# A change to a kernel

A Trainium2 kernel in raw Bass. Each change is traced through the code before it is run; then its result is given, and at the end why.

## The inputs

From the reference program:

~~~python
D_MODEL = 1024
BATCH = 1
SEQ = 1024
DEPTH = 2
DEC_BATCH = 8
DEC_SEQ = 1
PAST_LEN = 4096
PAGE_SIZE = 128
N_MIXERS = 2
N_CONV_LAYERS = (DEPTH + 1) // 2
N_ATTN_LAYERS = DEPTH // 2
CONV_WIDTH = 3
N_HEADS = 8
QK_NOPE_DIM = 128
QK_ROPE_DIM = 64
V_HEAD_DIM = 128
Q_LORA_RANK = 384
KV_LORA_RANK = 256
D_FF = 2816
ROPE_THETA = 10000.0
RMS_EPS = 1e-6
Q_BLOCK = 128
N_MOD = 6
ATTN_SCALE = (QK_NOPE_DIM + QK_ROPE_DIM) ** -0.5
kernel_name = 'hybrid_shortconv_mla_convffn_step'
~~~

The reference program's inputs, by name, type and shape:

~~~text
x_prompt: float32 [1, 1024, 1024]
x_sample: float32 [8, 1, 1024]
cache_kv_latent: float32 [1, 320, 128, 256]
cache_k_rope: float32 [1, 320, 128, 64]
state_mixconv: float32 [1, 8, 2, 1024]
state_ffnconv: float32 [2, 8, 2, 2816]
page_table: int32 [8, 32]
c_prompt: float32 [1, 1024]
c_sample: float32 [8, 1024]
mod_w: float32 [2, 1024, 6144]
mod_b: float32 [2, 6144]
norm_mix_pre: float32 [2, 1024]
norm_mix_post: float32 [2, 1024]
norm_ffn_pre: float32 [2, 1024]
norm_ffn_post: float32 [2, 1024]
sc_w_in: float32 [1, 1024, 3072]
sc_conv_w: float32 [1, 3, 1024]
sc_w_out: float32 [1, 1024, 1024]
mla_w_qa: float32 [1, 1024, 384]
mla_qa_norm: float32 [1, 384]
mla_w_qb: float32 [1, 384, 1536]
mla_w_kva: float32 [1, 1024, 320]
mla_kv_norm: float32 [1, 256]
mla_w_kvb: float32 [1, 256, 2048]
mla_w_o: float32 [1, 1024, 1024]
ffn_w_in: float32 [2, 1024, 5632]
ffn_conv_w: float32 [2, 3, 2816]
ffn_conv_b: float32 [2, 2816]
ffn_w_out: float32 [2, 2816, 1024]
~~~

## The kernel

This version passes the check below. Parts that the changes do not touch are left out, as marked.

~~~python
from contextlib import ExitStack, contextmanager
import numpy as np
import concourse.bass as bass
from concourse import mybir
F32 = mybir.dt.float32
F32R = mybir.dt.float32r
BF16 = mybir.dt.bfloat16
I32 = mybir.dt.int32
ALU = mybir.AluOpType
ACT = mybir.ActivationFunctionType
AX = mybir.AxisListType
P = 128
D = 1024
KD = D // P
TP = 1024
NS = 8
T = TP + NS
KT_TOK = TP // P
F = 2816
KF = F // P
UC, NU = T // 3, 3
PL = TP - (NU - 1) * UC
RB = UC // 4
H = 8
DN, DR, DV = 128, 64, 128
# ... lines 26 to 30 left out
EPS = 1e-6
SCALE = float(DN + DR) ** -0.5
NEG = -1e30
# ... lines 34 to 40 stand in the diff
    def __init__(self, slot, done, before, kt, loads):
        self.slot, self.done, self.before, self.kt, self.loads = slot, done, before, kt, loads
def block_plan():
    last, loads = [0] * 9, [0] * 9
    blocks, first = [], {}
    def add(stage, slots, kts, dmas=None):
        first[stage] = len(blocks)
        for n, (s, kt) in enumerate(zip(slots, kts)):
            loads[s] += 16 * (dmas[n] if dmas else 1)
            blocks.append(Block(s, len(blocks) + 1, last[s], kt, loads[s]))
            last[s] = len(blocks)
    resident = [5, 6, 7, 8, 0, 1, 2, 3]
    after = [4, 5] + [n % 5 for n in range(2 * KF - 2 + NU * KD * len(PARTS22))]
# ... lines 54 to 63 left out
class Tally:
    def __init__(self, n=0):
        self.n, self.loops = n, []
    def __call__(self, more=0):
        value = self.n + more
        for i, per in self.loops:
            value = i * per + value
        return value
    def add(self, k=1):
        self.n += k
def wait(eng, sem, value):
    if isinstance(value, int) and value <= 0:
        return
    eng.wait_ge(sem, value)
@contextmanager
def loop(eng, trips, per):
    entry = {t: t.n for t in per}
    with eng.Fori(0, trips) as i:
        for t, k in per.items():
            t.loops.append((i, k))
        yield i
    for t, k in per.items():
        assert t.n - entry[t] == k, (t.n - entry[t], k)
        t.n += (trips - 1) * k
        t.loops.pop()
def build(nc, ins, outs):
# ... lines 90 to 98 left out
        at = room[0]
# ... lines 100 to 102 left out
    def at(name, shape, off, dt=F32):
        assert name not in names
        names.add(name)
        return nc.alloc_sbuf_tensor_at(name, shape, dt, offset=off, align_bytes=8)
    T4, U4 = T * 4, UC * 4
    WB = KD * P * 4
    A_H = arena(2 * KD * T4)
    A_U = arena(38528)
    A_W = arena(4 * 2 * WB)
    A_A = arena(2 * KF * U4)
    A_C = arena(11136)
    A_S = arena(2752)
    assert room[0] <= nc.sbuf_usable_end, (room[0], nc.sbuf_usable_end)
    A_M, A_MW, A_MA = A_U, A_U + KD * T4, A_U + KD * T4 + 9 * WB
    xT = at("xT", [P, KD, T], A_U)
# ... lines 118 to 133 left out
    off = A_U + 2 * KD * U4 + 2 * WB
# ... lines 135 to 138 left out
    def small(name, shape, dt=F32):
        n = int(np.prod(shape[1:])) * (2 if dt == BF16 else 4)
        off = c0[0]
        c0[0] += (n + 31) // 32 * 32
        assert c0[0] <= A_S, name
        return at(name, shape, off, dt)
    modv = small("modv", [P, 2 * MODS * KD, MLANES])
    vec = small("vec", [P, 4, P])
    ident = small("ident", [P, P])
# ... lines 148 to 150 left out
    prev_mix = small("prev_mix", [P, KD, NS])
    prev_ffn = small("prev_ffn", [P, 2, KF, NS])
    sqx = [small("sqx0", [P, UC]), at("sqx1", [P, UC], A_S)]
    ss_x = at("ss_x", [P, UC], A_S + U4)
    tmp_s = small("tmp_s", [P, KD, NS])
    root_t = small("root_t", [P, 3, 4 * NU])
# ... lines 157 to 187 stand in the diff
    qn_hi = at("qn_hi", [P, KQ, T], A_M + KQ * T4, F32R)
    sqm = [at(f"sqm{i}", [P, T], A_M + (2 * KQ + i) * T4) for i in range(2)]
    kvbV = at("kvbV", [P, KC, H, DV], A_M + 2 * KQ * T4)
    kno = at("kno", [P, H, TP], A_M)
    v_sb = at("v_sb", [P, H, KT_TOK, DV], A_H)
    qno = at("qno", [P, H, T], A_H + KT_TOK * D * 4)
    assert KT_TOK * D * 4 + H * T4 <= 2 * KD * T4
    wn_hi = at("wn_hi", [P, KQ, H, DN], A_MW, F32R)
    off = slots_at[1]
# ... lines 197 to 203 left out
    off = A_MW
# ... lines 205 to 216 left out
    off = A_A + KQ * H * (DN + DR) * 4
    assert A_A - A_MA + KQ * H * (DN + DR) * 4 + 3 * T4 <= H * T4
    rsm = at("rsm", [P, T], off)
    off = A_MA
# ... lines 221 to 230 left out
    off = A_S
# ... lines 232 to 250 left out
    off = A_MW + KC * KTB + KTB // 2
# ... lines 252 to 255 left out
    off = kT_at[1] + KC * KTB + KTB // 2
# ... lines 257 to 263 left out
    off = (off + 31) // 32 * 32
# ... lines 265 to 267 left out
    with ExitStack() as ctx:
        ps = ctx.enter_context(nc.psum_tensor("ps", [P, 8, 512], F32))
        def bank(b):
            return ps[:, b, :]
        def upset(s):
            return ps[:, 3 * s:3 * s + NU, 0:UC]
        rs, stat_b = ps[:, 2, 0:UC], ps[0:RB, 2, UC:UC + 4]
        def chunked(ap):
            return ap.rearrange("p (c n) -> p c n", c=NU)
        def sem(name):
# ... lines 278 to 289 stand in the diff
        a_e, mul_done, conv_done, act_done = sem("a_e"), sem("mul_done"), sem("conv_done"), sem("act_done")
        g_ready, g_out = sem("g_ready"), [sem("g_out0"), sem("g_out1")]
# ... lines 292 to 295 left out
        so_added, sx_ready, sx_added = sem("so_added"), sem("sx_ready"), sem("sx_added")
        stat_ready, var_ready, root_ready = sem("stat_ready"), sem("var_ready"), sem("root_ready")
        inv_ready, rs_ready, invm_ready, rsm_ready = sem("inv_ready"), sem("rs_ready"), sem("invm_ready"), sem("rsm_ready")
        xc_in, t_done, x_new, x_out = sem("xc_in"), sem("t_done"), sem("x_new"), sem("x_out")
        u_ready, hh_ready, h_ready = sem("u_ready"), sem("hh_ready"), sem("h_ready")
# ... lines 301 to 341 left out
        def up_cols(c):
            return slice(c * UC, (c + 1) * UC)
        def ring(j):
            return bank(3 + j % 5)
        def kt_part(m, j):
# ... lines 347 to 352 stand in the diff
        AL0 = {"so": 0, "d0": 2, "op": 8, "d1": 11}
        def parts_of(d):
# ... lines 355 to 407 left out
        def _(sp):
            def load(n, src):
                k = blocks[n]
                wait(sp, w_done, k.before)
# ... lines 412 to 419 stand in the diff
            vrows(0, 123, kv_norm.rearrange("l (m p) -> (l m) p", p=P))
            for n, v in enumerate((n_mix_pre, n_mix_post, n_ffn_pre, n_ffn_post)):
                vrows(1, 16 * n, v.rearrange("l (m p) -> (l m) p", p=P))
            vrows(1, 64, ffn_conv_b.rearrange("l (m p) -> (l m) p", p=P))
            for l in range(2):
# ... lines 425 to 441 stand in the diff
                if d % 2 == 0:
                    for m in range(KD):
                        load(n + m, src[:, :, m * P:(m + 1) * P])
# ... lines 445 to 450 left out
            def load_ffn(l):
                n = first[f"f{l}"]
                for f in range(KF):
# ... lines 454 to 456 left out
            for f in range(KD):
# ... lines 458 to 466 stand in the diff
            for m in range(KC):
                load(n1 + m, block_cols(w_kva, m * P))
            src = w_kva.rearrange("(k p) m -> p k m", p=P)
            k = blocks[n1 + 2]
            wait(sp, w_done, k.before)
# ... lines 472 to 475 left out
            sp.wait_ge(h_ready, 3 * NU)
            sp.dma_start(wq_raw[:].rearrange("p k h n -> p k (h n)"), w_qb.rearrange("(k p) m -> p k m", p=P)
                         ).then_inc(wq_in, 16)
            for g in range(2):
                sp.dma_start(tabC[g * DR:(g + 1) * DR, :], rope_tab[0:DR, :]).then_inc(tab_in, 16)
                sp.dma_start(tabS[g * DR:g * DR + DR // 2, :], rope_tab[DR + DR // 2:P, :]).then_inc(tab_in, 16)
                sp.dma_start(tabS[g * DR + DR // 2:(g + 1) * DR, :], rope_tab[DR:DR + DR // 2, :]).then_inc(tab_in, 16)
# ... lines 483 to 485 left out
            sp.wait_ge(qn_r, NU)
# ... lines 487 to 508 left out
        def _(pool):
# ... lines 510 to 554 left out
            def down_moves(d):
# ... lines 556 to 566 left out
                pool.wait_ge(h_ready, NU * (d + 1) + 1)
# ... lines 568 to 572 left out
                store_x(d, 1)
# ... lines 574 to 580 stand in the diff
            load_act(0, 0)
            load_act(0, 1)
            store_tail(D, mix_p, mix_s[:, 1, :], 2)
# ... lines 584 to 637 left out
            for c in range(NU):
                for t0, n in y_tiles(c):
                    pool.wait_ge(yt_ea, yt + 1)
                    pool.wait_ge(yt_ed, yt + 1)
                    dst = y_sample if t0 == PL and c == NU - 1 else y_prompt[c * UC + t0:c * UC + t0 + n, :]
# ... lines 643 to 653 left out
            pool.wait_ge(state_out, 16 * 3)
# ... lines 655 to 657 left out
        def _(act):
            split = [0]
            def hi_to(n):
                while split[0] <= min(n, len(blocks) - 1):
                    k = blocks[split[0]]
                    act.wait_ge(raw_ready[k.slot], k.loads)
                    act.activation(w_hi[k.slot][:, 0:k.kt, :], w_raw[k.slot][:, 0:k.kt, :], ACT.Copy
                                   ).then_inc(hi_ready, 1)
                    split[0] += 1
# ... lines 667 to 692 stand in the diff
            def square_x(j, m, src, tiles):
                wait(act, x_new, KD * j + m + 1 - KD * NU if j >= NU else 0)
                wait(act, sx_added, 7 * j + max(1, m - 2) if m >= 2 else 7 * j - 1 + m)
                act.activation(tiles[m % 2][:], src[:, m, :], ACT.Square).then_inc(sx_ready, 1)
            def h_round(j, m, u, b):
                c = j % NU
                act.wait_ge(u_ready, KD * j + m + 1)
                if m == 0 and c == NU - 1:
                    act.activation(h_hi[:, :, TP:T], u[:, :, PL:UC], ACT.Copy)
                n = UC if c < NU - 1 else PL
                act.activation(h_hi[:, m, c * UC:c * UC + n], u[:, m, 0:n], ACT.Identity, bias=b[:, m, 0:1]
# ... lines 704 to 717 stand in the diff
                v, n = o_ready(d, c, m)
                act.wait_ge(v, n)
                i = KD * c + m
                if i == 0 and d != 2:
                    stage = ("sc", "f0", None, "f1")[d]
                    act.wait_ge(tail_out, 32 * (d + 1 if d < 2 else 3))
                    for u in range(2):
                        act.wait_ge(g_out[u], 8 * (UP0[stage] + (KF if d else KD)))
# ... lines 726 to 728 left out
                wait(act, so_added, k + max(1, m - 2) if m >= 2 else k - 1 + m)
# ... lines 730 to 732 left out
            def act_hi_group(d, i):
                c, k0, k1 = groups_of(d)[i]
                g = AL0[DOWN[d]] + i
                hi, _, raw = act_at(d, c, k0, k1)
# ... lines 737 to 740 left out
            def down8(d):
# ... lines 742 to 744 left out
                B = mod(l, 3)
# ... lines 746 to 790 left out
            def down22(d):
# ... lines 792 to 795 left out
                B = mod(1, 0)
# ... lines 797 to 842 left out
            def gate_hi(stage, f, dst):
                act.wait_ge(g_ready, UP0[stage] + f + 1)
                act.activation(dst[:, f, :], g_sb[f % 2][:, 0:UC], ACT.Copy).then_inc(gh_ready, 1)
            def conv_in(stage, f, n, parity):
                k = blocks[n]
                act.wait_ge(w_done, k.done)
                wait(act, conv_done, UP0[stage] + f)
                act.activation(chunked(a_sb[:, 2:2 + T]), upset(parity), ACT.Copy).then_inc(a_e, 1)
            hi_to(2)
            for f in range(KD):
                b = first["sc"] + 3 * f
                hi_to(b + 4)
                if f == 0:
# ... lines 856 to 863 stand in the diff
                act.preload_act_table(ACT.Silu)
                stage, n0 = f"f{l}", first[f"f{l}"]
                for f in range(KF):
                    b = n0 + 2 * f
                    hi_to(b + 3)
# ... lines 869 to 878 left out
            def square_root_m(n, k):
                act.wait_ge(varm_ready, n)
                act.activation(t_root[:, 0:k], t_var[:, 0:k], ACT.Sqrt).then_inc(rootm_ready, 1)
# ... lines 882 to 937 left out
            def vk_out(j, dst):
                act.wait_ge(vk_mm, j + 1)
                src = ring(j) if len(dst.shape) == 2 else ring(j).rearrange("p (h n) -> p h n", n=DV)
# ... lines 941 to 1022 left out
            act.activation(ovs[:], bank(0)[:, 0:H * NS].rearrange("p (h b) -> p h b", h=H), ACT.Copy).then_inc(ov_e, 1)
# ... lines 1024 to 1027 left out
        def _(dve):
            steps = Tally()
            split = [0]
            def step(ins):
                ins.then_inc(dve_step, 1)
                steps.add()
            def settle():
                dve.wait_ge(dve_step, steps())
            def lo_to(n):
                while split[0] <= min(n, len(blocks) - 1):
                    k = blocks[split[0]]
                    dve.wait_ge(hi_ready, k.done)
                    dve.tensor_tensor(w_lo[k.slot][:, 0:k.kt, :], w_raw[k.slot][:, 0:k.kt, :],
                                      w_hi[k.slot][:, 0:k.kt, :].bitcast(F32), ALU.subtract
                                      ).then_inc(w_ready, 1)
# ... lines 1043 to 1090 stand in the diff
                step(dve.tensor_tensor(w, dst, v, ALU.mult))
# ... lines 1092 to 1098 stand in the diff
                dve.wait_ge(root_ready, q)
                newton(4, inv_ready)
            def rs_in(q):
                dve.wait_ge(rs_ready, q)
            def add_squares(n, m, dst, tiles, sem_):
                wait(dve, sem_, n + m - 1)
                dve.tensor_tensor(dst[:], (tiles[0] if m == 1 else dst)[:], tiles[m % 2][:], ALU.add).then_inc(sem_, 1)
            def add_x(j, m, tiles):
                dve.wait_ge(sx_ready, KD * j + m + 1)
                add_squares(7 * j, m, ss_x, tiles, sx_added)
            def add_o(d, c, m):
# ... lines 1110 to 1128 stand in the diff
            def h_low(j, u, B, ms):
                c = j % NU
                n = UC if c < NU - 1 else PL
                for m in ms:
# ... lines 1133 to 1138 left out
                    if m == KD - 1:
                        ins.then_inc(h_ready, 1)
# ... lines 1141 to 1149 left out
            def scale_tiles(d, c, G, ms):
                n = UC if c < NU - 1 else PL
                t = 24 * d + KD * c
                for m in ms:
                    dve.scalar_tensor_tensor(o_sb[:, m, 0:n], o_sb[:, m, 0:n], G[:, m, 0:1], rs[:, 0:n],
                                             ALU.mult, ALU.mult).then_inc(t_done, 1)
                dve.wait_ge(xc_in, 16 * (NU * d + c + 1))
# ... lines 1157 to 1169 stand in the diff
            def act_lo_group(d, i):
                c, k0, k1 = groups_of(d)[i]
# ... lines 1172 to 1178 left out
            def down8(d, kt, t0):
                b, l, j0 = first[DOWN[d]], d // 2, NU * (d + 1)
                G, A, B = mod(l, 2), mod(l, 4), mod(l, 3)
# ... lines 1182 to 1236 left out
            def down22(d, t0):
# ... lines 1238 to 1240 left out
                G, A, B = mod(l, 5), mod(1, 1), mod(1, 0)
# ... lines 1242 to 1315 left out
            def gate(stage, f, n, parity):
                k = blocks[n]
                dve.wait_ge(w_done, k.done)
                wait(dve, g_out[f % 2], 8 * UP0[stage] + 16 * (f // 2))
                dve.tensor_tensor(chunked(g_sb[f % 2][:]), chunked(y_sb[:]), upset(parity), ALU.mult).then_inc(g_ready, 1)
# ... lines 1321 to 1324 left out
            def conv_start(h):
                dve.wait_ge(h_ready, h)
# ... lines 1327 to 1331 left out
            for f in range(KD):
                b = first["sc"] + 3 * f
                if f:
                    gate("sc", f - 1, b - 1, 1 - f % 2)
# ... lines 1336 to 1341 stand in the diff
                dve.tensor_tensor(chunked(a_sb[:, 2:2 + T]), chunked(a_sb[:, 2:2 + T]), upset(1 - f % 2), ALU.mult
                                  ).then_inc(mul_done, 1)
                lo_to(b + 5)
# ... lines 1345 to 1350 stand in the diff
            dve.sem_inc(tail_ready, 1)
            gate_low("sc", KD - 1, act8_hi, act8_lo)
            down8(0, KD, 0)
            def up(l):
                stage, n0 = f"f{l}", first[f"f{l}"]
                conv_start(NU * (2 * l + 2))
                for f in range(KF):
                    b = n0 + 2 * f
                    if f:
                        dve.wait_ge(act_done, l * KF + f)
# ... lines 1361 to 1367 left out
                dve.wait_ge(act_done, l * KF + KF)
                gate(stage, KF - 1, first[f"d{l}"] - 1, 1)
                dve.wait_ge(g_ready, UP0[stage] + KF)
# ... lines 1371 to 1542 left out
            dve.sem_inc(cmb_dve, 1)
# ... lines 1544 to 1549 left out
            dve.sem_inc(cmb_dve, 1)
# ... lines 1551 to 1557 left out
        def _(pe):
# ... lines 1559 to 1626 stand in the diff
                                    skip_group_check=True)
                return ins
            def spread(out, k0):
                for t in range(4):
# ... lines 1631 to 1636 stand in the diff
                token_sums(stat_b, ss_x).then_inc(stat_ready, 1)
            def stat_o(q, d, c):
                pe.wait_ge(so_added, 7 * (NU * d + c + 1))
                wait(pe, var_ready, q - 1)
                token_sums(stat_b, ss_o).then_inc(stat_ready, 1)
            def spread_x(q, d, c):
                pe.wait_ge(inv_ready, q)
                pe.wait_ge(t_done, 24 * d + KD * (c + 1))
                spread(rs, 0).then_inc(rs_ready, 1)
            def spread_o(q, d, c):
                pe.wait_ge(inv_ready, q)
                if d < 3 or c == 0:
                    pe.wait_ge(u_ready, KD * (NU * (d + 1) + c))
                else:
                    pe.wait_ge(t_done, 24 * d + KD * c)
# ... lines 1652 to 1662 stand in the diff
                    pe.matmul(o, w_hi[k.slot][:, t, :], h_hi[:, t, up_cols(c)], start=t == 0, stop=False)
                    pe.matmul(o, w_hi[k.slot][:, t, :], h_lo[:, t, up_cols(c)], start=False, stop=False)
                    ins = pe.matmul(o, w_lo[k.slot][:, t, :], h_hi[:, t, up_cols(c)], start=False, stop=t == KD - 1)
# ... lines 1666 to 1675 left out
            def out_tile(d, c, m, between):
# ... lines 1677 to 1681 left out
                for n, (k0, k1) in enumerate(parts):
# ... lines 1683 to 1691 left out
                    hi, lo, _ = act_at(d, c, k0, k1)
# ... lines 1693 to 1747 left out
            def ahead(d, a, v):
                h = NU * (d + 1)
                pe.wait_ge(h_ready, h + 2)
                wait(pe, o_e, 24 * d + 16 + 4)
# ... lines 1752 to 1757 left out
                pe.wait_ge(h_ready, h + 3)
# ... lines 1759 to 1761 left out
            for c in range(NU):
# ... lines 1763 to 1778 stand in the diff
                ahead(2 * l, b, b + 1)
                for f in range(1, KF):
# ... lines 1781 to 1790 left out
            def spread_m(n):
# ... lines 1792 to 1795 left out
                else:
                    pe.wait_ge(lat_r, 1)
                    wait(pe, qn_t, n - 3)
# ... lines 1799 to 1913 left out
            def scores(n):
# ... lines 1915 to 1922 left out
                for b in range(i // 4 + 1):
# ... lines 1924 to 1926 left out
                    if b == i // 4:
                        pe.matmul(out[:, k1 - P:k1], ident_b[:], mask_b[:], start=False, stop=False,
                                  skip_group_check=True)
# ... lines 1930 to 1977 left out
            def decode_scores(m):
# ... lines 1979 to 1984 left out
                for k in range(KC):
                    for g in range(4):
                        pe.matmul(rows(g), qlat[:, k, b, :], kT[z][k][:, g * 512:(g + 1) * 512], start=k == 0, stop=False,
                                  skip_group_check=True)
# ... lines 1989 to 2036 left out
            for k in range(KC):
                o = bank(3)[:, k * NS * H:(k + 1) * NS * H]
                pe.matmul(o, lat_row[:, k * P:(k + 1) * P], e_diag[:].rearrange("p b h -> p (b h)"), start=True, stop=False,
                          skip_group_check=True)
# ... lines 2041 to 2063 left out
def rope_table():
    half = DR // 2
# ... lines 2066 to 2070 left out
def kernel(**inputs):
# ... lines 2072 to 2074 left out
    arrays, ins, outs = {}, [], []
    for name in _INS:
# ... lines 2077 to 2082 left out
        ins.append(nc.dram_tensor(f"in_{name}", a.shape, mybir.dt.from_np(a.dtype), kind="ExternalInput").ap())
    arrays["in_rope"] = rope_table()
    ins.append(nc.dram_tensor("in_rope", (P, T), F32, kind="ExternalInput").ap())
    for name, shape in _OUTS:
        outs.append(nc.dram_tensor(f"out_{name}", shape, F32, kind="ExternalOutput").ap())
# ... lines 2088 to 2090 left out
~~~

## The check

Each version is built for the chip and then run in the instruction-level simulator with its race detector on. The run must end, and the outputs must be finite and agree with the reference within bounds. A version can fail by a data race, a semaphore race, a deadlock, NaN or inf, wrong values, a read of memory that it has not written, or a refusal by the build. The simulator fills memory that was never written with NaN and refuses most reads of bytes that still belong to an earlier tile.

## Change 1, to the kernel above

~~~diff
--- before.py
+++ after.py
@@ -34,7 +34,8 @@
 TAIL = 2 + NS
 MODS = 6
 MLANES = 1 + NS
-MB = 512
+MH = 3 * D
+MG = MH // 8
 PARTS8 = [(0, 8)]
 PARTS22 = [(0, 8), (8, 16), (16, 22)]
 class Block:
@@ -157,31 +158,35 @@
     t_var, t_root, t_inv = root_t[0:RB, 0, :], root_t[0:RB, 1, :], root_t[0:RB, 2, :]
     rows16 = small("rows16", [P, 2 * NS], I32)
     part8 = small("part8", [P, 1], I32)
+    csT = small("csT", [P, KD, MLANES])
     VA, VB = vec[:, 0, :], vec[:, 1, :]
     v_modb, v_scw, v_qan, v_kvn = VA[:, 0:96], VA[:, 96:120], VA[:, 120:123], VA[:, 123:125]
     v_norm = VB[:, 0:64]
     v_cb = VB[:, 64:108]
     x_in = at("x_in", [P, KT_TOK, D], A_H)
-    mod_raw = [at(f"mod_raw{b}", [P, KD, MB], A_H + KT_TOK * D * 4 + b * KD * MB * 4) for b in range(2)]
-    off = A_A
+    mod_raw = [at(f"mod_raw{b}", [P, MH], o + i * MH * 4)
+               for b, (o, i) in enumerate(((A_W, 0), (A_W, 1), (A_H + KT_TOK * D * 4, 0), (A_H + KT_TOK * D * 4, 1)))]
+    mod_late = [at(f"mod_late{b}", [P, MH], A_A + 2 * KD * U4 + b * MH * 4) for b in range(3)]
+    u8 = at("u8", [P, KD, UC], A_A)
+    sqs = [at(f"sqs{i}", [P, UC], A_A + KD * U4 + i * U4) for i in range(2)]
+    off = A_A + KD * U4 + 2 * U4
     xs_in = at("xs_in", [NS, D], off); off += D * 4
     c_in = at("c_in", [MLANES, D], off); off += D * 4
     packs = at("packs", [P, 4, P], off); off += 4 * P * 4
     mix_in = at("mix_in", [2 * NS, D], off); off += D * 4
     ffn_in = at("ffn_in", [2 * NS, 2, F], off); off += 2 * F * 4
     csil = at("csil", [MLANES, D], off); off += D * 4
-    csT = at("csT", [P, KD, MLANES], off); off += 512
     ptmp = at("ptmp", [P, KF, NS], off); off += 1024
-    mrow = [at(f"mrow{i}", [MLANES, MB], off + i * MB * 4) for i in range(2)]; off += 2 * MB * 4
+    mrow = [at("mrow0", [P, 2, MG], off)]; off += 2 * MG * 4
     assert off <= A_A + 2 * KF * U4
-    u8 = at("u8", [P, KD, UC], A_A)
-    sqs = [at(f"sqs{i}", [P, UC], A_A + KD * U4 + i * U4) for i in range(2)]
     off = A_U
     a_sb = at("a_sb", [P, 2 + T], off); off += (2 + T) * 4 + 24
     y_sb = at("y_sb", [P, T], off); off += T4
     g_sb = [at(f"g_sb{i}", [P, T], off + i * T4) for i in range(2)]; off += 2 * T4
     tail = at("tail", [P, KF, TAIL], off); off += KF * TAIL * 4 + 16
     tail_t = at("tail_t", [TAIL, F], A_U)
+    off = (off + 31) // 32 * 32
+    mrow.append(at("mrow1", [P, 2, MG], off)); off += 2 * MG * 4
     assert off <= slots_at[4] and F * 4 <= 3 * T4
     q_raw = at("q_raw", [P, KQ, T], A_M)
     qn_lo = at("qn_lo", [P, KQ, T], A_M, F32R)
@@ -278,12 +283,12 @@
             return ctx.enter_context(nc.semaphore(name))
         const_ready = sem("const_ready")
         vec_in, c_loaded, mix_loaded, ffn_loaded = sem("vec_in"), sem("c_loaded"), sem("mix_loaded"), sem("ffn_loaded")
-        x_loaded, xs_loaded, state_out = sem("x_loaded"), sem("xs_loaded"), sem("state_out")
+        x_loaded, xs_loaded, state_out = [sem("x_loaded0"), sem("x_loaded1")], sem("xs_loaded"), sem("state_out")
         csil_ready = sem("csil_ready")
         setup_t, setup_e = sem("setup_t"), sem("setup_e")
-        xt_t, xt_e = sem("xt_t"), sem("xt_e")
-        mod_loaded = [sem("mod_loaded0"), sem("mod_loaded1")]
-        mod_mm, mrow_e = sem("mod_mm"), sem("mrow_e")
+        xt_t, xt_ea, xt_ed = sem("xt_t"), sem("xt_ea"), sem("xt_ed")
+        mod_loaded = [sem(f"mod_loaded{b}") for b in range(4)]
+        mod_mm, mod_ea, mod_ed = sem("mod_mm"), sem("mod_ea"), sem("mod_ed")
         mod_t, mod_done = sem("mod_t"), sem("mod_done")
         raw_ready = [sem(f"raw_ready{i}") for i in range(9)]
         hi_ready, w_ready, w_done = sem("hi_ready"), sem("w_ready"), sem("w_done")
@@ -347,6 +352,21 @@
             if j < 8:
                 return kT[m % 2][j // 4][:, (j % 4) * 512:(j % 4 + 1) * 512]
             return kTr[m % 2][:, (j - 8) * 512:(j - 7) * 512]
+        def mod_tile(j):
+            if j < KD:
+                return mod_raw[j % 4], j % 4, 16 * (j // 4 + 1)
+            b = (j - KD) % 3
+            return mod_late[b], b, 32 + 16 * ((j - KD) // 3 + 1)
+        def mod_src(j):
+            h, k = j // KD, j % KD
+            return mod_w[h // 2][k * P:(k + 1) * P, h % 2 * MH:(h % 2 + 1) * MH]
+        MOD_STEPS = {p: (KD + 2 * i, KD + 2 * i + 1) for i, p in enumerate((1, 2, 3, 4, 6, 7, 8, 9, 11, 12, 13, 14))}
+        MOD_PART = {j: p for p, js in MOD_STEPS.items() for j in js}
+        MOD_TURN = {5: 1, 10: 2, 15: 3}
+        def modg(h, b):
+            return modv[:, h * 24 + 12 * b:h * 24 + 12 * (b + 1), :].rearrange("p (g i) c -> p i g c", g=4)
+        def modb(h, b):
+            return v_modb[:, h * 24 + 12 * b:h * 24 + 12 * (b + 1)].rearrange("p (g i) -> p i g", g=4)
         blocks, first = block_plan()
         UP0 = {"sc": 0, "f0": KD, "f1": KD + KF}
         DOWN = ["so", "d0", "op", "d1"]
@@ -412,8 +432,23 @@
                 sp.dma_start(w_raw[k.slot][:, 0:k.kt, :], src).then_inc(raw_ready[k.slot], 16)
             def vrows(t, r0, src):
                 sp.dma_start(packs[r0:r0 + src.shape[0], t, :], src).then_inc(vec_in, 16)
+            def load_mod(j):
+                dst, b, _ = mod_tile(j)
+                if KD <= j < KD + 3:
+                    sp.wait_ge(setup_e, 2)
+                if j >= KD + 3:
+                    sp.wait_ge(mod_mm, j - 2)
+                elif 4 <= j < KD:
+                    sp.wait_ge(mod_mm, j - 3)
+                sp.dma_start(dst[:], mod_src(j)).then_inc(mod_loaded[b], 16)
             sp.dma_start(c_in[0:1, :], c_prompt).then_inc(c_loaded, 16)
             sp.dma_start(c_in[1:MLANES, :], c_sample).then_inc(c_loaded, 16)
+            for z in range(2):
+                sp.dma_start(x_in[:, 4 * z:4 * z + 4, :], x_prompt[512 * z:512 * z + 512, :].rearrange("(t p) d -> p t d", p=P)
+                             ).then_inc(x_loaded[z], 16)
+            sp.dma_start(xs_in[:], x_sample).then_inc(xs_loaded, 16)
+            for j in range(4):
+                load_mod(j)
             vrows(0, 0, mod_b.rearrange("l (m p) -> (l m) p", p=P))
             vrows(0, 96, sc_conv_w.rearrange("k (m p) -> (k m) p", p=P))
             vrows(0, 120, qa_norm.rearrange("l (m p) -> (l m) p", p=P))
@@ -425,17 +460,9 @@
                 vrows(2 + l, 0, ffn_conv_w[l].rearrange("k (m p) -> (k m) p", p=P))
             sp.dma_start(mix_in[:], state_mix.rearrange("b k d -> (b k) d")).then_inc(mix_loaded, 16)
             sp.dma_start(ffn_in[:], state_ffn.rearrange("l b k d -> (b k) l d")).then_inc(ffn_loaded, 16)
-            sp.dma_start(x_in[:], x_prompt.rearrange("(t p) d -> p t d", p=P)).then_inc(x_loaded, 16)
-            sp.dma_start(xs_in[:], x_sample).then_inc(xs_loaded, 16)
-            mods = Tally(1)
-            for l in range(2):
-                with loop(sp, MODS, {mods: 2}) as i:
-                    for b in range(2):
-                        c = sp.snap(i * (2 * MB) + b * MB)
-                        sp.wait_ge(mod_mm, mods())
-                        mods.add()
-                        sp.dma_start(mod_raw[b][:], mod_w[l][:, bass.ds(c, MB)].rearrange("(k p) m -> p k m", p=P)
-                                     ).then_inc(mod_loaded[b], 16)
+            for j in range(4, KD):
+                load_mod(j)
+            sp.wait_ge(mod_mm, 6)
             def load_down(d, w):
                 src = w.rearrange("(k p) m -> p k m", p=P)
                 n = first[DOWN[d]]
@@ -458,9 +485,15 @@
                 for u, c in enumerate((D, 2 * D, 0)):
                     n = 3 * f + u
                     if n == 4:
+                        for j in range(KD, KD + 3):
+                            load_mod(j)
                         sp.wait_ge(h_ready, NU)
                         sp.wait_ge(x_saved, 16 * NU)
                     load(n, block_cols(sc_w_in, c + f * P))
+                    for j in range(KD + 3, 4 * KD):
+                        if MOD_PART[j - 3] + 5 == n:
+                            load_mod(j)
+            sp.wait_ge(mod_mm, 4 * KD)
             load_down(0, sc_w_out)
             load_ffn(0)
             n1 = first["m1"]
@@ -574,7 +607,8 @@
                 pool.wait_ge(h_ready, NU * (d + 1) + 2)
                 load_x(d, 2)
                 store_x(d, 2)
-            pool.wait_ge(xt_e, 2 * (KT_TOK + 1))
+            pool.wait_ge(xt_ea, KT_TOK + 1)
+            pool.wait_ge(xt_ed, KT_TOK + 1)
             for c in range(NU):
                 pool.dma_start(x_d[c], xT[:, :, up_cols(c)]).then_inc(x_saved, 16)
             store_g("sc", KD)
@@ -667,26 +701,14 @@
             act.preload_act_table(ACT.Silu)
             act.wait_ge(c_loaded, 32)
             act.activation(csil[:], c_in[:], ACT.Silu).then_inc(csil_ready, 1)
-            n = 0
             for t in range(KT_TOK + 1):
                 w = P if t < KT_TOK else NS
-                for half in range(2):
-                    act.wait_ge(xt_t, n + 1)
-                    act.activation(xT[:, 4 * half:4 * half + 4, t * P:t * P + w],
-                                   bank(5 + n % 3).rearrange("p (k t) -> p k t", k=4)[:, :, 0:w], ACT.Copy
-                                   ).then_inc(xt_e, 1)
-                    n += 1
-            mms, turned = Tally(2), Tally(-2)
-            def mod_evac():
-                for b in range(2):
-                    act.wait_ge(mod_mm, mms(1))
-                    wait(act, mod_t, turned(1))
-                    mms.add()
-                    turned.add()
-                    act.activation(mrow[b][:], bank(b)[0:MLANES, :], ACT.Copy).then_inc(mrow_e, 1)
-            mod_evac()
-            with loop(act, 2 * MODS - 1, {mms: 2, turned: 2}):
-                mod_evac()
+                act.wait_ge(xt_t, 2 * t + 1)
+                act.activation(xT[:, 0:4, t * P:t * P + w], bank(3 + 2 * t % 3).rearrange("p (k t) -> p k t", k=4)[:, :, 0:w],
+                               ACT.Copy).then_inc(xt_ea, 1)
+            def mod_evac(h):
+                act.wait_ge(mod_mm, KD * (h + 1))
+                act.activation(mrow[h > 0][:, 0, :], bank(6)[:, 0:MG], ACT.Copy).then_inc(mod_ea, 1)
             def root(q):
                 act.wait_ge(var_ready, q)
                 act.activation(t_root[:, 0:4], t_var[:, 0:4], ACT.Sqrt).then_inc(root_ready, 1)
@@ -704,14 +726,17 @@
                                ).then_inc(hh_ready, 1)
             def mod(l, kind):
                 return modv[:, (l * MODS + kind) * KD:(l * MODS + kind + 1) * KD, :]
-            act.wait_ge(xt_e, 2 * (KT_TOK + 1))
             act.preload_act_table(ACT.Sqrt)
+            act.wait_ge(xt_ea, KT_TOK + 1)
+            act.wait_ge(xt_ed, KT_TOK + 1)
             for c in range(NU):
                 for m in range(KD):
                     square_x(c, m, xT[:, :, up_cols(c)], sqs)
-                root(c + 1)
-                if c == 0:
-                    hi_to(1)
+            act.wait_ge(var_ready, NU)
+            act.activation(t_root, t_var, ACT.Sqrt).then_inc(root_ready, NU)
+            mod_evac(0)
+            hi_to(1)
+            for c in range(NU):
                 for m in range(KD):
                     h_round(c, m, u8, mod(0, 0))
             def out_tile(d, c, m):
@@ -856,8 +881,14 @@
                     act.wait_ge(x_saved, 16 * NU)
                 else:
                     gate_hi("sc", f - 1, act8_hi)
+                if f == 5:
+                    mod_evac(3)
                 conv_in("sc", f, b, f % 2)
+                if f == 3:
+                    mod_evac(2)
                 hi_to(b + 5)
+                if f == 1:
+                    mod_evac(1)
             gate_hi("sc", KD - 1, act8_hi)
             down8(0)
             def up(l):
@@ -1043,48 +1074,53 @@
                     split[0] += 1
             dve.wait_ge(rows_ready, 1)
             dve.tensor_scalar(part8[:], part8[:], 4, None, ALU.arith_shift_right).then_inc(rows_ready, 1)
+            step(dve.memset(ps[:, 6:8, :], 0.0))
+            settle()
+            dve.sem_inc(setup_e, 1)
             dve.wait_ge(setup_t, 1)
-            for t, r in enumerate((125, 108, 66, 66)):
-                step(dve.tensor_copy(vec[:, t, 0:r], bank(0)[:, t * P:t * P + r]))
-            dve.wait_ge(setup_t, 2)
             dve.tensor_copy(csT[:], bank(1)[:, 0:KD * MLANES].rearrange("p (k c) -> p k c", k=KD)).then_inc(setup_e, 1)
-            settle()
-            def taps(b, kt, w, dst):
-                state = bank(b)[:, 0:kt * 2 * NS].rearrange("p (m b k) -> p m b k", m=kt, b=NS)
+            for t in range(KT_TOK + 1):
+                w = P if t < KT_TOK else NS
+                dve.wait_ge(xt_t, 2 * t + 2)
+                dve.tensor_copy(xT[:, 4:8, t * P:t * P + w],
+                                bank(3 + (2 * t + 1) % 3).rearrange("p (k t) -> p k t", k=4)[:, :, 0:w]).then_inc(xt_ed, 1)
+            def taps(src, kt, w, dst):
+                state = src.rearrange("p (m b k) -> p m b k", m=kt, b=NS)
                 for k, out in ((0, dst), (1, ptmp[:, 0:kt, :])):
                     step(dve.tensor_tensor(out, state[:, :, :, k],
                                            w[:, k * kt:(k + 1) * kt].unsqueeze(2).to_broadcast([P, kt, NS]), ALU.mult))
                 settle()
                 step(dve.tensor_tensor(dst, dst, ptmp[:, 0:kt, :], ALU.add))
                 settle()
-            dve.wait_ge(setup_t, 3)
-            taps(2, KD, v_scw, prev_mix[:])
-            for l in range(2):
-                dve.wait_ge(setup_t, 4 + l)
-                taps(3 + l, KF, vec[:, 2 + l, :], prev_ffn[:, l])
-            dve.sem_inc(setup_e, 1)
-            mods = Tally()
-            with loop(dve, MODS, {mods: 4}) as i:
-                for b in range(4):
-                    mods.add()
-                    dve.wait_ge(mod_t, mods())
-                    m0 = i * 16 + 4 * b
-                    dve.tensor_tensor(modv[:, bass.ds(m0, 4), :],
-                                      bank(2 + b % 2)[:, 0:4 * MLANES].rearrange("p (m c) -> p m c", m=4),
-                                      v_modb[:, bass.ds(m0, 4)].unsqueeze(2).to_broadcast([P, 4, MLANES]),
-                                      ALU.add).then_inc(mod_done, 1)
-            dve.wait_ge(mod_done, 4 * MODS)
+            def vectors_in():
+                dve.wait_ge(setup_t, 2)
+                for t, r in enumerate((125, 108, 66, 66)):
+                    step(dve.tensor_copy(vec[:, t, 0:r], bank(0)[:, t * P:t * P + r]))
+                settle()
+                dve.wait_ge(setup_t, 5)
+                taps(bank(2)[:, 0:2 * NS * KD], KD, v_scw, prev_mix[:])
+                for l, src in enumerate((bank(2)[:, P:P + 2 * NS * KF], bank(1)[:, P:P + 2 * NS * KF])):
+                    taps(src, KF, vec[:, 2 + l, :], prev_ffn[:, l])
+                dve.sem_inc(setup_e, 1)
             def mod(l, kind):
                 return modv[:, (l * MODS + kind) * KD:(l * MODS + kind + 1) * KD, :]
             def gain(n, l):
                 return v_norm[:, (2 * n + l) * KD:(2 * n + l + 1) * KD].unsqueeze(2).to_broadcast([P, KD, MLANES])
-            for l in range(2):
-                for s in range(2):
-                    step(dve.scalar_tensor_tensor(mod(l, 3 * s + 1), mod(l, 3 * s + 1), 1.0, gain(2 * s, l),
-                                                  ALU.add, ALU.mult))
-                    step(dve.tensor_tensor(mod(l, 3 * s + 2), mod(l, 3 * s + 2), gain(2 * s + 1, l), ALU.mult))
-            settle()
-            def newton(k, sem_):
+            def mod_evac(h):
+                dve.wait_ge(mod_mm, KD * (h + 1))
+                dve.tensor_copy(mrow[h > 0][:, 1, :], bank(7)[:, 0:MG]).then_inc(mod_ed, 1)
+            def mod_finish(h):
+                l, s = h // 2, h % 2
+                dve.wait_ge(mod_t, h + 1)
+                for b in range(2):
+                    dve.tensor_tensor(modg(h, b), bank(6 + b)[:, 0:MG].rearrange("p (i g w) -> p i g w", g=4, w=32)[:, :, :, 0:MLANES],
+                                      modb(h, b).unsqueeze(3).to_broadcast([P, 3, 4, MLANES]), ALU.add).then_inc(mod_done, 1)
+                dve.wait_ge(mod_done, 2 * (h + 1))
+                step(dve.scalar_tensor_tensor(mod(l, 3 * s + 1), mod(l, 3 * s + 1), 1.0, gain(2 * s, l),
+                                              ALU.add, ALU.mult))
+                step(dve.tensor_tensor(mod(l, 3 * s + 2), mod(l, 3 * s + 2), gain(2 * s + 1, l), ALU.mult))
+                settle()
+            def newton(k, sem_, by=1):
                 dst, v, w = t_inv[:, 0:k], t_var[:, 0:k], t_root[:, 0:k]
                 step(dve.reciprocal(dst, w))
                 settle()
@@ -1092,7 +1128,7 @@
                 settle()
                 step(dve.scalar_tensor_tensor(w, w, -0.5, dst, ALU.mult, ALU.mult))
                 settle()
-                dve.scalar_tensor_tensor(dst, w, 1.5, dst, ALU.add, ALU.mult).then_inc(sem_, 1)
+                dve.scalar_tensor_tensor(dst, w, 1.5, dst, ALU.add, ALU.mult).then_inc(sem_, by)
             def inv_root(q):
                 dve.wait_ge(stat_ready, q)
                 dve.tensor_scalar(t_var[:, 0:4], stat_b, 1.0 / D, EPS, ALU.mult, ALU.add).then_inc(var_ready, 1)
@@ -1110,19 +1146,19 @@
                 if m:
                     dve.wait_ge(o_e, 24 * d + KD * c + m + 1)
                     add_squares(7 * (NU * d + c), m, ss_o, sq, so_added)
-            def modulate_s(j, x, u, A, B):
+            def modulate_s(j, x, u, A, B, rs):
                 step(dve.tensor_tensor(tmp_s[:], x[:, :, -NS:], A[:, :, 1:MLANES], ALU.mult))
                 settle()
                 step(dve.tensor_tensor(tmp_s[:], tmp_s[:], rs[:, PL:UC].unsqueeze(1).to_broadcast([P, KD, NS]), ALU.mult))
                 settle()
                 step(dve.tensor_tensor(u[:, :, PL:UC], tmp_s[:], B[:, :, 1:MLANES], ALU.add))
                 settle()
-            def modulate(j, x, u, A, B):
+            def modulate(j, x, u, A, B, rs=rs):
                 c = j % NU
                 n = UC
                 if c == NU - 1:
                     n = PL
-                    modulate_s(j, x, u, A, B)
+                    modulate_s(j, x, u, A, B, rs)
                 for m in range(KD):
                     dve.scalar_tensor_tensor(u[:, m, 0:n], x[:, m, 0:n], A[:, m, 0:1], rs[:, 0:n], ALU.mult, ALU.mult
                                              ).then_inc(u_ready, 1)
@@ -1157,13 +1193,20 @@
                 for m in ms:
                     dve.wait_ge(t_done, t + m + 1)
                     dve.tensor_tensor(xc[:, m, 0:n], xc[:, m, 0:n], o_sb[:, m, 0:n], ALU.add).then_inc(x_new, 1)
-            dve.wait_ge(xt_e, 2 * (KT_TOK + 1))
             for c in range(NU):
+                wait(dve, stat_ready, c)
                 for m in range(1, KD):
                     add_x(c, m, sqs)
-                inv_root(c + 1)
+            dve.wait_ge(stat_ready, NU)
+            dve.tensor_scalar(t_var, ps[0:RB, 2, UC:UC + 4 * NU], 1.0 / D, EPS, ALU.mult, ALU.add).then_inc(var_ready, NU)
+            dve.wait_ge(root_ready, NU)
+            newton(4 * NU, inv_ready, NU)
+            vectors_in()
+            mod_evac(0)
+            mod_finish(0)
+            for c in range(NU):
                 rs_in(c + 1)
-                modulate(c, xT[:, :, up_cols(c)], u8, mod(0, 1), mod(0, 0))
+                modulate(c, xT[:, :, up_cols(c)], u8, mod(0, 1), mod(0, 0), bank((2, 5, 2)[c])[:, 0:UC])
                 if c == 0:
                     lo_to(1)
                 h_low(c, u8, mod(0, 0), range(KD))
@@ -1336,6 +1379,12 @@
                 lo_to(b + 4)
                 if f:
                     gate_low("sc", f - 1, act8_hi, act8_lo)
+                if f == 2:
+                    mod_finish(1)
+                if f == 3:
+                    mod_evac(2)
+                if f == 5:
+                    mod_evac(3)
                 dve.wait_ge(a_e, f + 1)
                 k = blocks[b + 1]
                 dve.wait_ge(w_done, k.done)
@@ -1345,6 +1394,12 @@
                 dve.wait_ge(mul_done, f + 1)
                 conv("sc", f, v_scw, KD, prev_mix)
                 dve.wait_ge(conv_done, f + 1)
+                if f == 1:
+                    mod_evac(1)
+                if f == 3:
+                    mod_finish(2)
+                if f == 5:
+                    mod_finish(3)
             gate("sc", KD - 1, first["so"] - 1, (KD - 1) % 2)
             dve.wait_ge(g_ready, KD)
             settle()
@@ -1559,68 +1614,36 @@
             def trans(out, in_):
                 r = in_.shape[0]
                 return pe.transpose(out, in_, ident[0:r, 0:r])
-            pe.sem_inc(mod_mm, 2)
-            pe.wait_ge(const_ready, 5)
-            pe.wait_ge(vec_in, 16 * 11)
-            for t, r in enumerate((125, 108, 66, 66)):
-                ins = trans(bank(0)[:, t * P:t * P + r], packs[0:r, t, :])
-            ins.then_inc(setup_t, 1)
-            pe.wait_ge(csil_ready, 1)
-            for k in range(KD):
-                ins = trans(bank(1)[:, k * MLANES:(k + 1) * MLANES], csil[:, k * P:(k + 1) * P])
-            ins.then_inc(setup_t, 1)
-            pe.wait_ge(mix_loaded, 16)
-            for k in range(KD):
-                ins = trans(bank(2)[:, k * 2 * NS:(k + 1) * 2 * NS], mix_in[:, k * P:(k + 1) * P])
-            ins.then_inc(setup_t, 1)
-            pe.wait_ge(ffn_loaded, 16)
-            for l in range(2):
-                for k in range(KF):
-                    ins = trans(bank(3 + l)[:, k * 2 * NS:(k + 1) * 2 * NS], ffn_in[:, l, k * P:(k + 1) * P])
-                ins.then_inc(setup_t, 1)
-            pe.wait_ge(x_loaded, 16)
-            pe.wait_ge(xs_loaded, 16)
-            for n in range(2 * (KT_TOK + 1)):
-                t, half = n // 2, n % 2
-                wait(pe, xt_e, n - 2)
-                for k in range(4):
-                    c = (4 * half + k) * P
-                    src = x_in[:, t, c:c + P] if t < KT_TOK else xs_in[:, c:c + P]
-                    w = P if t < KT_TOK else NS
-                    ins = trans(bank(5 + n % 3)[:, k * P:k * P + w], src)
-                ins.then_inc(xt_t, 1)
-            pe.wait_ge(setup_e, 2)
-            mods, evacs, turns = [Tally(), Tally()], Tally(), Tally()
-            def mod_product(b):
-                mods[b].add(16)
-                pe.wait_ge(mod_loaded[b], mods[b]())
-                wait(pe, mrow_e, evacs(-1))
-                evacs.add()
-                for k in range(KD):
-                    ins = pe.matmul(bank(b)[0:MLANES, :], csT[:, k, :], mod_raw[b][:, k, :],
-                                    start=k == 0, stop=k == KD - 1)
+            def mod_product(j):
+                src, b, n = mod_tile(j)
+                h, k = j // KD, j % KD
+                pe.wait_ge(mod_loaded[b], n)
+                if k == 0:
+                    wait(pe, mod_done, 2 * h)
+                for g in range(8):
+                    ins = pe.matmul(bank(6 + g // 4)[32 * (g % 4):32 * (g % 4) + MLANES, 0:MG], csT[:, k, :],
+                                    src[:, g * MG:(g + 1) * MG], start=k == 0, stop=k == KD - 1, skip_group_check=True)
                 ins.then_inc(mod_mm, 1)
-            def mod_turn(b):
-                pe.wait_ge(mrow_e, turns(1))
-                wait(pe, mod_done, turns(-1))
-                turns.add()
-                for m in range(4):
-                    ins = pe.matmul(bank(2 + b)[:, m * MLANES:(m + 1) * MLANES], mrow[b][:, m * P:(m + 1) * P],
-                                    ident[0:MLANES, 0:MLANES], start=True, stop=True)
+            def mod_turn(h):
+                pe.wait_ge(mod_ea, h + 1)
+                pe.wait_ge(mod_ed, h + 1)
+                for b in range(2):
+                    for i in range(3):
+                        ins = trans(bank(6 + b)[:, i * P:(i + 1) * P], mrow[h > 0][:, b, i * P:(i + 1) * P])
                 ins.then_inc(mod_t, 1)
-            mod_product(0)
-            mod_product(1)
-            mod_turn(0)
-            mod_product(0)
-            mod_turn(1)
-            mod_product(1)
-            mod_turn(0)
-            with loop(pe, 2 * MODS - 2, {mods[0]: 16, mods[1]: 16, evacs: 2, turns: 2}):
-                mod_product(0)
-                mod_turn(1)
-                mod_product(1)
-                mod_turn(0)
-            mod_turn(1)
+            def mods_after(p):
+                for j in MOD_STEPS.get(p, ()):
+                    mod_product(j)
+                if p in MOD_TURN:
+                    mod_turn(MOD_TURN[p])
+            def first_stat(c):
+                pe.wait_ge(sx_added, 7 * (c + 1))
+                token_sums(ps[0:RB, 2, UC + 4 * c:UC + 4 * c + 4], ss_x).then_inc(stat_ready, 1)
+            def first_spread(c):
+                pe.wait_ge(inv_ready, NU)
+                if c == 2:
+                    pe.wait_ge(u_ready, KD)
+                spread(bank((2, 5, 2)[c])[:, 0:UC], 4 * c).then_inc(rs_ready, 1)
             def token_sums(out, src):
                 for t in range(src.shape[1] // RB):
                     ins = pe.matmul(out[:, t:t + 1], src[:, t * RB:(t + 1) * RB], ones[:, 0:1], start=True, stop=True,
@@ -1631,6 +1654,54 @@
                     ins = pe.matmul(out[:, t * RB:(t + 1) * RB], t_inv[:, k0 + t:k0 + t + 1].to_broadcast([RB, P]),
                                     ident[0:RB, 0:RB], start=True, stop=True, skip_group_check=True)
                 return ins
+            pe.wait_ge(const_ready, 5)
+            pe.wait_ge(csil_ready, 1)
+            for k in range(KD):
+                ins = trans(bank(1)[:, k * MLANES:(k + 1) * MLANES], csil[:, k * P:(k + 1) * P])
+            ins.then_inc(setup_t, 1)
+            for n in range(2 * (KT_TOK + 1)):
+                t, half = n // 2, n % 2
+                if n in (0, 8):
+                    pe.wait_ge(x_loaded[n // 8], 16)
+                if n == 2 * KT_TOK:
+                    pe.wait_ge(xs_loaded, 16)
+                if n >= 3:
+                    pe.wait_ge((xt_ea, xt_ed)[(n - 3) % 2], (n - 3) // 2 + 1)
+                for k in range(4):
+                    c = (4 * half + k) * P
+                    src = x_in[:, t, c:c + P] if t < KT_TOK else xs_in[:, c:c + P]
+                    w = P if t < KT_TOK else NS
+                    ins = trans(bank(3 + n % 3)[:, k * P:k * P + w], src)
+                ins.then_inc(xt_t, 1)
+            pe.wait_ge(setup_e, 2)
+            mod_product(0)
+            first_stat(0)
+            mod_product(1)
+            mod_product(2)
+            first_stat(1)
+            mod_product(3)
+            first_stat(2)
+            pe.wait_ge(vec_in, 16 * 11)
+            for t, r in enumerate((125, 108, 66, 66)):
+                ins = trans(bank(0)[:, t * P:t * P + r], packs[0:r, t, :])
+            ins.then_inc(setup_t, 1)
+            mod_product(4)
+            mod_product(5)
+            pe.wait_ge(mix_loaded, 16)
+            for k in range(KD):
+                ins = trans(bank(2)[:, k * 2 * NS:(k + 1) * 2 * NS], mix_in[:, k * P:(k + 1) * P])
+            ins.then_inc(setup_t, 1)
+            pe.wait_ge(ffn_loaded, 16)
+            for l in range(2):
+                for k in range(KF):
+                    ins = trans(bank(2 - l)[:, P + k * 2 * NS:P + (k + 1) * 2 * NS], ffn_in[:, l, k * P:(k + 1) * P])
+                ins.then_inc(setup_t, 1)
+            mod_product(6)
+            mod_product(7)
+            mod_turn(0)
+            pe.wait_ge(setup_e, 3)
+            for c in range(NU):
+                first_spread(c)
             def stat_x(q, j):
                 pe.wait_ge(sx_added, 7 * (j + 1))
                 wait(pe, var_ready, q - 1)
@@ -1652,11 +1723,6 @@
                 spread(rs, 0).then_inc(rs_ready, 1)
             def q_post(d, c):
                 return NU + 6 * d + (2 * c if d < 3 else c) + 1
-            for c in range(NU):
-                stat_x(c + 1, c)
-                pe.wait_ge(inv_ready, c + 1)
-                wait(pe, u_ready, KD * c)
-                spread(rs, 0).then_inc(rs_ready, 1)
             def product(n, o, c, between=None):
                 k = blocks[n]
                 for t in range(KD):
@@ -1763,16 +1829,21 @@
                 pe.wait_ge(h_ready, c + 1)
                 up_part(b, 0, [c])
                 up_part(b + 1, 1, [c])
+            mods_after(1)
             pe.wait_ge(a_e, 1)
             up_part(b + 2, 0, range(NU))
+            mods_after(2)
             for f in range(1, KD):
                 p, n = f % 2, b + 3 * f
                 pe.wait_ge(mul_done, f)
                 up_part(n, p, range(NU))
+                mods_after(3 * f)
                 pe.wait_ge(g_ready, f)
                 up_part(n + 1, 1 - p, range(NU))
+                mods_after(3 * f + 1)
                 pe.wait_ge(a_e, f + 1)
                 up_part(n + 2, p, range(NU))
+                mods_after(3 * f + 2)
             down(0, KD, 1, 0)
             def ffn(l):
                 b, u0 = first[f"f{l}"], UP0[f"f{l}"]
~~~

### Trace

**Step 1. Hunks in order.**
- Constants: `MB` goes. `MH`=3072, `MG`=384.
- Buffers: `csT` moves to a small (288 B). `mod_raw` becomes four [P,3072] tiles in A_W and A_H. `mod_late` is three tiles in A_A, and the setup staging moves up in A_A. `mrow0` is in A_A, `mrow1` in A_U.
- Semaphores: `x_loaded` pair, `xt_ea`/`xt_ed`, `mod_loaded` x4, `mod_ea`/`mod_ed`.
- Helpers: `mod_tile`, `mod_src`, `MOD_STEPS`, `MOD_PART`, `MOD_TURN`, `modg`, `modb`.
- SP: `load_mod`, x loads early, tiles 4..7, `mod_mm` waits, late tiles between the conv weight blocks.
- Pool: waits on `xt_ea` and `xt_ed`, 9 each.
- ACT: even xT halves, `mod_evac`, one root for three chunks, evacs at f=1,3,5.
- DVE: memset of banks 6 and 7, odd halves, `vectors_in`, `mod_finish`, merged statistics, evacs and finishes at f=1,2,3,5.
- PE: products over groups in banks 6 and 7, turns, `first_stat`, `first_spread`, `mods_after(p)`.

**Step 2. Transposes of x.** PE writes bank 3+n%3. For n=3 it waits `xt_ea`>=1 (n=0 drained), for n=4 `xt_ed`>=1, for n=17 `xt_ea`>=8 (n=14, t=7). ACT reads bank `3 + 2 * t % 3`, which parses as (2t)%3 and matches n=2t. DVE matches n=2t+1. n=8 is t=4, the first tile of the second load, and its wait is `x_loaded[1]`. Each bank has one user at a time.

**Step 3. Shapes of the products and the turn.** Group g writes partitions 32(g%4)..+9 of bank 6+g//4, columns 0:384. That is 1536 B, inside a bank, and each group has its own quadrant, so `start` of one does not clear another. Are the other 23 rows of a quadrant ever written before `mod_evac` reads them? `step(dve.memset(ps[:, 6:8, :], 0.0))`, `settle()`, then the first `setup_e` increment. PE waits for 2 before `mod_product(0)`, so they hold zero. After a turn they hold finite turned values. Transposed column i*128+32g+lane is block 12b+3g+i, which `modg` names. The operands have three free dims.

**Step 4. Interleaving with the convolution.** MOD_STEPS: p=1..4 for j=8..15, p=6..9 for 16..23, p=11..14 for 24..31. SP loads j=11,12 after block 6 and waits for 9,10. In general its wait at block n is on p=n-5, the same place as the block reuse if the slots cycle by five.
- f=1: evac(1) needs `mod_mm`>=16 (p=4), which PE reaches before it waits `a_e`>=2. ACT's evac follows `conv_in`, so nothing cycles.
- f=2: `mod_finish(1)` waits `mod_t`>=2 (p=5). p=6 then waits `mod_done`>=4.
- f=3: DVE's evac(2) waits for 24 (p=9), after `mul_done`>=3, which DVE gave at f=2. Turn(2) waits for 3 and 3, both given.
- f=5: evac(3) waits for 32 (p=14). Turn(3) is p=15.

`mrow1` is rewritten by evac(2) only after `mod_mm`>=24, which PE reaches after turn(1). No cycle appears.

**Step 5. `mrow1` in A_U.** 4160+4128+8256+896=17440, already a multiple of 32 relative to A_U, and its end is 20512. It lies under `xT`. ACT waits `x_saved` at f=0, and DVE's evac follows `a_e`, so the old bytes are free.

**Step 6. The setup region of A_A in bytes.** U4=1376. `u8` takes 0..11008 and `sqs` reaches 13760. Then: `xs_in` to 17856, `c_in` to 21952, `packs` to 24000, `mix_in` to 28096, `ffn_in` to 50624, `csil` to 54720, `ptmp` to 55744, `mrow0` to 58816. `mod_late` starts at 2\*KD\*U4 = 22016: tile 0 is 22016..34304, tile 1 reaches 46592, tile 2 reaches 58880. So tile 0 lies on `packs`, `mix_in` and part of `ffn_in`. Tile 1 lies on `ffn_in`. Tile 2 lies on `ffn_in`, `csil`, `ptmp` and `mrow0`. Question: what holds the three late loads back until those are dead?

**Step 7. SP's road to j=8.** After `load_mod(7)` comes `sp.wait_ge(mod_mm, 6)`. Blocks 0..3 follow; the slot list for them is left out, but four raw/hi pairs fit A_W, and `last` starts at zero, so a first use has `before`=0 and no wait. At `n == 4` the code runs `load_mod(j)` for 8, 9, 10 ahead of `sp.wait_ge(h_ready, NU)`. Inside, `if KD <= j < KD + 3: sp.wait_ge(setup_e, 2)` is the only wait taken, because the next `if` needs j>=11 and its `elif` needs j<8.

**Step 8. What setup_e 2 says.** DVE raises it to 1 after the memset and to 2 with the `csT` copy, both before the first xT copy. The third comes at the end of `vectors_in()`. PE itself waits for 2 before product 0, so once `mod_mm` is 6 this wait is already met. It adds nothing for the staging.

**Step 9. What PE has done at mod_mm 6.** Its order is: pack transposes, product 4, product 5, then `pe.wait_ge(mix_loaded, 16)` with transposes that read `mix_in`, then `ffn_loaded` and the reads of `ffn_in`, then products 6 and 7. Packs are covered by PE's in-order matmuls. The `mix_in` and `ffn_in` reads come after the sixth increment, and nothing SP awaited covers them. The 44 `ffn_in` transposes may run while SP's DMA for tile 0 or 1 writes those bytes. Likewise `ptmp` is written and read in `taps` on DVE after `setup_t`>=5, and `mrow0` is written by both evac(0)s after `mod_mm`>=8 and read by `mod_turn(0)`, all without order against tile 2.

**Step 10. Could another chain supply the order?** The w_done waits of blocks 0..3 would do it only if a slot were reused among them. Any such wait would need h first, while the code places `h_ready` only from block 4, the first block outside A_W. DMA queue order does not help: the other party is PE, DVE or ACT, and the Trainium skill's DMA page gives only the completion semaphore as ordering.

**Step 11. Remaining places.** `first_spread(2)` reuses bank 2 after `u_ready`>=8. Bank 5 is free after the xT reads. Bank 2's statistics at columns 344..355 are consumed by DVE before `setup_t`>=5, but PE's own `mix_in`/`ffn_in` transposes write columns 0..479 of bank 2 after only `vec_in` and `mod_mm` work. DVE's read into `t_var` waits `stat_ready`>=3 and nothing makes PE wait for `var_ready` there: a second unordered pair, PE write against DVE read in bank 2.

**Step 12. Weighing.** Products and turns fit. The late weight loads overwrite live setup staging behind a wait met long before, and bank 2 has an unordered write over the statistics. Both are missing orderings on the same bytes, which the race detector should meet before any value is compared. Wrong values would only be the later symptom. The forecast is a data race.

Verdict before the run: it fails with a data race (chance of passing: 4 in 100).

### Result

The version failed with a data race.

~~~text
PsumBankConflict: PSUM bank conflict (core 0): PE WRITE(ps) and the earlier DVE READ(ps) both use PSUM bank 2, partitions 0-31, and nothing orders them: the earlier instruction is DVE instruction #34 and engine PE is only synchronized with DVE instructions through #33.
Prior Instruction I-4376 : DVE TensorScalarPtr out=[dt.float32@root_t_103_set:[[36, 86], [1, 12]]] in=[dt.float32@ps_set+1368:[[4096, 86], [1, 12]], 0.0009765625, 0.000001] op0=AluOpType.mult reverse0=False op1=AluOpType.add reverse1=False apply_transpose=False is_tensor_scalar_addr=False is_scalar_tensor_tensor=False is_tensor_tensor_scan=False negate_second_output=False  update:S[var_ready]+=3
Current Instruction I-8206 :  PE Matmult wait:S[mix_loaded]>=16 out=[dt.float32@ps_set+1024:[[4096, 128], [1, 16]]] in=[dt.float32@ident_93_set:[[128, 16], [1, 16]], dt.float32@mix_in_121_set:[[1024, 16], [1, 128]]] start_tensor_calc=True stop_tensor_calc=True is_transpose=True tile_size=(32, 128) tile_position=(0, 0) 
~~~

## Trying a fix

Step 11 found it: I-8206, PE's `mix_in` transpose, meets DVE #34's twelve-column `t_var` read in bank 2. `pe.wait_ge(var_ready, NU)` supplies the order. Steps 7-9's late loads need `mod_t` 1, which covers the staging, `mrow0` and product 6's wait on `mod_loaded[2]`.

~~~diff
--- before.py
+++ after.py
@@ -436,5 +436,5 @@
                 dst, b, _ = mod_tile(j)
                 if KD <= j < KD + 3:
-                    sp.wait_ge(setup_e, 2)
+                    sp.wait_ge(mod_t, 1)
                 if j >= KD + 3:
                     sp.wait_ge(mod_mm, j - 2)
@@ -1688,4 +1688,5 @@
             mod_product(4)
             mod_product(5)
+            pe.wait_ge(var_ready, NU)
             pe.wait_ge(mix_loaded, 16)
             for k in range(KD):
~~~

`var_ready` reaches 3 when the merged read completes, and it needs only the three earlier `first_stat` calls. `mod_t` 1 follows both evacuations, `vectors_in()` and all staging transposes; turn 0 needs only tiles 0 to 7, loaded before block 4. Neither wait closes a cycle. The risk left is an overlap or count in left-out lines that the first conflict hid, such as the users of slot 4 or `tail` beside `mrow1`. Chance of passing: 83 in 100.

The patched version failed with a data race.

~~~text
RaceCondition: Single-core race (core 0)
WRITE(u8_115) without proper synchronization with prior op READ(u8_115) which is DVE instruction #67, but this WRITE is only synchronized with DVE instructions through #64.
Prior Instruction I-4431 : DVE TensorScalarPtr wait:S[hh_ready]>=1 out=[dt.float32r@h_lo_51_set:[[8256, 128], [1, 344]]] in=[dt.float32@u8_115_set:[[2752, 128], [1, 344]], dt.float32@modv_91_set:[[864, 128], [1, 1]], dt.float32@h_hi_50_set:[[8256, 128], [1, 344]]] op0=AluOpType.add reverse0=False op1=AluOpType.subtract reverse1=False apply_transpose=False is_tensor_scalar_addr=False is_scalar_tensor_tensor=True is_tensor_tensor_scan=False negate_second_output=False 
[cut]
~~~

### A second try, on top of the first

The bank 2 conflict is gone; another fault it hid now shows. DVE #67, I-4431, is `h_low` of chunk 0, tile 0 (`hh_ready` 1), reading `u8`. The current instruction is cut; it is likely `modulate`'s first write of chunk 1, on DVE too. The change merged the statistics before this loop, so `inv_root(c + 1)` and its settles no longer stand between one chunk's `h_low` and the next `modulate`. `rs_in(2)` waits on a spread that PE runs after `inv_ready` 3 alone; synchronization through #64 likely reflects chunk 0's `u_ready`. Nothing awaits the `h_low` reads. The repair must await them: `h_low` raises `h_ready` on its last tile, so `h_ready` at c before `modulate(c)` covers chunks 0 and 1, including the ACT reads that `hh_ready` reported.

~~~diff
--- before.py
+++ after.py
@@ -1207,4 +1207,5 @@
             for c in range(NU):
                 rs_in(c + 1)
+                wait(dve, h_ready, c)
                 modulate(c, xT[:, :, up_cols(c)], u8, mod(0, 1), mod(0, 0), bank((2, 5, 2)[c])[:, 0:UC])
                 if c == 0:
~~~

For chunk 0 the wait vanishes; for chunks 1 and 2 it waits on increments DVE has already issued, so it cannot deadlock. PE's `h_ready` waits of c + 1 confirm one increment per chunk. The `u8` reuse is then ordered on DVE and, through `hh_ready`, against ACT. What remains is another hidden race in the interleaved convolution part or in left-out users of the moved regions; the printed waits there trace clean. Chance of passing: 77 in 100.

The patched version passed the check.

The run confirms the three waits together, none alone; the version was not run on a chip. They cure both reported races. `mod_t` 1 rests on the code's order, since no message named the staging. It orders more than tiles 0 and 1 need: only tile 2 touches `mrow0`, yet they also wait for turn 0. The second message's current instruction is cut; that it is a write by `modulate` on DVE is read from the code, where nothing else printed writes `u8`. The second cause's "after `inv_ready` 3 alone" is false: PE has also passed `pe.wait_ge(setup_e, 3)`.

## Why change 1 failed

Two engines need an order for one PSUM bank and quadrant even where their columns differ. In the passing kernel the state transposes came before all statistics, and `stat_x` carried `wait(pe, var_ready, q - 1)`. By the PSUM page of the Trainium skill, a chip that overlaps such a write and read raises an error and can read wrong values.

The race detector also asks that VectorE's earlier reads of a buffer are known to be complete before VectorE writes it again. The settles in each chunk's `inv_root` gave that by the way.

The trace in hindsight. The forecast was right, and step 11 decided it, although it came late as "a second unordered pair" behind the staging.
Step 11 is false in "after only `vec_in` and `mod_mm` work": PE also waits for `mod_loaded`, `mix_loaded` and `ffn_loaded`.
Step 12's "missing orderings on the same bytes" holds for the later `ffn_in` transposes, which cover columns 344 to 355; the reported pair shares only bank and quadrant.
The staging fault of steps 6 to 9 recounts correctly (tiles 22016 to 58880), but no message tests it; the patched version orders it.
Step 10 leaned on the left-out slot list.
The trace missed the reuse of `u8` between chunks: it listed the merged statistics but did not ask what the removed settles had ordered on DVE itself.

To carry over. When several per-chunk statistics are merged into one deferred read of a PSUM bank, check that PE's next write in a quadrant of the bank that the read touches is ordered after that read, even in other columns, and that each buffer which the removed per-chunk waits protected still has an order.
